# A change to a kernel

A Trainium2 kernel in Tile. Each change is traced through the code before it is run; then its result is given, and at the end why.

## The inputs

From the reference program:

~~~python
D_MODEL = 2048
BATCH = 1
SEQ = 256
DEPTH = 2
MIX_WIDTH = 2048
CONV_WIDTH = 1024
CONV_KERNEL = 31
MOBA_HEADS = 8
MOBA_HEAD_DIM = 128
MOBA_WIDTH = MOBA_HEADS * MOBA_HEAD_DIM
MOBA_BLOCK = 256
MOBA_TOPK = 3
MOBA_QCHUNK = 32
EVEN_IN = 3 * CONV_WIDTH + 4 * MOBA_WIDTH
DSA_HEADS = 16
DSA_HEAD_DIM = 128
DSA_WIDTH = DSA_HEADS * DSA_HEAD_DIM
Q_LORA = 512
KV_LORA = 256
IDX_HEADS = 16
IDX_DIM = 64
DSA_TOPK_MAX = 256
DSA_QCHUNK = 128
ODD_IN = Q_LORA + KV_LORA + IDX_DIM + IDX_HEADS + DSA_WIDTH
N_EVEN = (DEPTH + 1) // 2
N_ODD = DEPTH // 2
EPS = 1e-6
DEPTH_2 = 1
N_DN_HEADS = 8
DN_HEAD_DIM = 128
DN_WIDTH = N_DN_HEADS * DN_HEAD_DIM
N_FOURIER_GROUPS = 8
FOURIER_GROUP_DIM = 128
FOURIER_WIDTH = N_FOURIER_GROUPS * FOURIER_GROUP_DIM
CONV_WIDTH_2 = 5
CHUNK = 64
D_FF = 4 * D_MODEL
N_BRANCHES = 2
SPLIT_SIZES = (DN_WIDTH, DN_WIDTH, DN_WIDTH, DN_WIDTH, FOURIER_WIDTH, 4 * N_DN_HEADS, N_BRANCHES * D_MODEL)
IN_WIDTH = int(sum(SPLIT_SIZES))
def setup_inputs(seed=0):
    out = dict(first_inputs(seed))
    for name, value in second_inputs(seed + 1).items():
        if name != "x":
            out[name + "_2"] = value
    return out
def setup_inputs(seed=0):
    import zlib
    import numpy as np
    out = dict(_drawn_inputs(seed))
    spreads = {}
    factors = {'even_norm': 7.755,
     'even_b_glu': 8.0,
     'even_b_dw': 6.25,
     'even_conv_ln_g': 8.0,
     'even_conv_ln_b': 8.0,
     'even_b_pw': 7.255,
     'odd_norm': 4.294,
     'odd_q_norm': 5.846,
     'odd_kv_norm': 8.0,
     'odd_ik_ln_g': 5.805,
     'odd_ik_ln_b': 6.809,
     'g_mix_2': 4.341,
     'g_dn_head_2': 22.498,
     'g_mlp_2': 12.021,
     'g_final_2': 8.425}
    for name, (base, spread) in spreads.items():
        noise = np.random.default_rng([zlib.crc32(name.encode()), seed]).standard_normal(out[name].shape)
        drawn = base * np.exp(spread * noise) if base else spread * noise
        out[name] = jnp.asarray(drawn.astype(out[name].dtype))
    for name, factor in factors.items():
        out[name] = (out[name] * factor).astype(out[name].dtype)
    return out
~~~

## The kernel

This version passes the check below. Parts that the changes do not touch are left out, as marked.

~~~python
import math
from functools import partial
from contextlib import ExitStack
import numpy as np
import concourse.bass as bass
import concourse.tile as tile
from concourse import mybir
from concourse._compat import with_exitstack
F32 = mybir.dt.float32
F32R = mybir.dt.float32r
BF16 = mybir.dt.bfloat16
AF = mybir.ActivationFunctionType
ALU = mybir.AluOpType
AX = mybir.AxisListType
PSUM = bass.MemoryType.PSUM
P = 128
T = 256
D = 2048
EPS = 1e-6
EPS2 = 128 * EPS * EPS
NEG = -1e30
GONE = -3e38
RK, RB = 2, 5
WK, WB = 2, 3
PACE = 1.4
DB = 7
PACE2 = 0.57
Y1, Y2 = 8, 8
ORD = ((0, 1, 2, 3), (4, 5, 6, 7, 8, 9))
COLS = [
    ("even_norm", 16), ("b_glu", 16), ("b_dw", 8), ("ln_g", 8), ("ln_b", 8), ("b_pw", 8),
    ("odd_norm", 16), ("q_norm", 4), ("kv_norm", 2), ("ik_g", 1), ("ik_b", 1),
    ("final_norm", 16), ("g_mix", 16), ("g_mlp", 16), ("g_head", 1), ("w_dw", 248), ("conv_w", 120),
]
COL_AT = {}
_n = 0
for _k, _w in COLS:
    COL_AT[_k] = (_n, _w)
    _n += _w
NCOLS = _n
@with_exitstack
def body(ctx: ExitStack, tc: tile.TileContext, I, out, stop=None, dbg=None):
    nc = tc.nc
    cst = ctx.enter_context(tc.tile_pool(name="cst", bufs=1))
    wp = ctx.enter_context(tc.tile_pool(name="wp", bufs=3))
    act = ctx.enter_context(tc.tile_pool(name="act", bufs=4))
    tmp = ctx.enter_context(tc.tile_pool(name="tmp", bufs=2))
    pan = ctx.enter_context(tc.tile_pool(name="pan", bufs=2, space=PSUM))
    pms = ctx.enter_context(tc.tile_pool(name="pms", bufs=4, space=PSUM))
    g0 = cst.tile([P, 16], F32, name="g0")
    with tc.high_priority():
        nc.sync.dma_start(g0, I["cols"][:, 0:16])
    cols = cst.tile([P, NCOLS], F32, name="cols")
    nc.gpsimd.dma_start(cols, I["cols"])
    kons = cst.tile([P, 128 + 384], F32, name="kons")
    nc.gpsimd.dma_start(kons, I["kons"])
    ident = kons[:, 0:128]
    cmask = kons[:, 128:512]
    ones = cst.tile([P, P], F32, name="ones")
    nc.vector.memset(ones, 1.0)
    eps = cst.tile([P, 1], F32, name="eps")
    nc.vector.memset(eps, EPS)
    eps2 = cst.tile([P, 1], F32, name="eps2")
    nc.vector.memset(eps2, EPS2)
    def col(name, j, n=1):
        o, _ = COL_AT[name]
        return cols[:, o + j : o + j + n]
    blk = ExitStack()
    b1 = blk.enter_context(tc.tile_pool(name="b1", bufs=1))
    xres = b1.tile([P, 2, D], F32, name="xres")
    def ms(name, tag="ms"):
        return pms.tile([P, 512], F32, name=name, tag=tag, bufs=2)
    def mb(name):
        return ms(name, "mb")
    def ps_panel(name):
        return pan.tile([P, 2, 512], F32, name=name, tag="pan")
    aside, due = [], [0.0]
    def split_w(raw, nk, ncol, name):
        with tc.high_priority():
            hi = wp.tile([P, WK, 512], F32R, name=f"wh_{name}", tag="wh", bufs=WB)
            lo = wp.tile([P, WK, 512], F32R, name=f"wl_{name}", tag="wl", bufs=WB)
            h, l = hi[:, :nk, :ncol], lo[:, :nk, :ncol]
            nc.scalar.copy(h, raw)
            sub = nc.vector.tensor_sub(l, raw, h.bitcast(F32))
        if aside:
            with tc.issue_after(sub.ins):
                due[0] += PACE * nk
                while aside and due[0] >= 1:
                    due[0] -= 1
                    aside.pop(0)()
        if behind:
            with tc.issue_after(sub.ins):
                run_behind(PACE2 * nk)
        return h, l
    behind, paid = [], [0.0]
    def run_behind(us=None):
        paid[0] += us or 0
        while behind and (us is None or paid[0] > 0):
            try:
                paid[0] -= next(behind[0])
            except StopIteration:
                behind.pop(0)
        if not behind:
            paid[0] = 0.0
    def finish_aside():
        while aside:
            aside.pop(0)()
    uid = [0]
    here = [b1]
    def gemm(W, c0, ncol, kts, xs, mode, ps, before=None):
        n = len(kts)
        at = 0
        rk = 2 if before else RK
        for s in range(0, n, rk):
            grp = kts[s : s + rk]
            uid[0] += 1
            if before and s % 4 == 0:
                before(s // 4)
            with tc.high_priority():
                raw = wp.tile([P, RK, 512], F32, name=f"wr_{uid[0]}", tag="wr", bufs=RB)
                nc.sync.dma_start(
                    raw[:, : len(grp), :ncol],
                    W[grp[0] * P : (grp[-1] + 1) * P, c0 : c0 + ncol].rearrange(
                        "(k p) c -> p k c", p=P
                    ),
                )
            for u in range(0, len(grp), WK):
                sub = grp[u : u + WK]
                wh, wl = split_w(raw[:, u : u + len(sub), :ncol], len(sub), ncol, f"{uid[0]}_{u}")
                for k, kt in enumerate(sub):
                    xh, xl = xs(kt)
                    first, last = at == 0, at == n - 1
                    at += 1
                    if mode == "A":
                        for tt in range(2):
                            o = ps[:, tt, :ncol]
                            t0, t1 = tt * P, (tt + 1) * P
                            nc.tensor.matmul(o, xh[:, t0:t1], wh[:, k, :], start=first, stop=False)
                            nc.tensor.matmul(o, xh[:, t0:t1], wl[:, k, :], start=False, stop=False)
                            nc.tensor.matmul(o, xl[:, t0:t1], wh[:, k, :], start=False, stop=last)
                    else:
                        for j in range((ncol + P - 1) // P):
                            m = min(P, ncol - j * P)
                            o = ps[:m, j // 2, (j % 2) * T : (j % 2 + 1) * T]
                            c = slice(j * P, j * P + m)
                            st = first and j % 2 == 0
                            nc.tensor.matmul(o, wh[:, k, c], xh, start=st, stop=False, skip_group_check=True)
                            nc.tensor.matmul(o, wh[:, k, c], xl, start=False, stop=False, skip_group_check=True)
                            nc.tensor.matmul(o, wl[:, k, c], xh, start=False, stop=last, skip_group_check=True)
    def panel_pair(name, dt=F32R, tag="x"):
        h = act.tile([P, 4, T], dt, name=f"{name}h", tag=f"{tag}h")
        l = act.tile([P, 4, T], dt, name=f"{name}l", tag=f"{tag}l")
        return h, l
    def lookup(pairs):
        return lambda kt: (pairs[kt // 4][0][:, kt % 4, :], pairs[kt // 4][1][:, kt % 4, :])
    def split(hi, lo, src):
        nc.scalar.copy(hi, src)
        nc.vector.tensor_sub(lo, src, hi.bitcast(F32))
    def rsqrt_of(o, ss, n, add=EPS):
        uid[0] += 1
        w = ss.shape[1]
        pool = here[0] if w > 2 else tmp
        a = pool.tile([P, w], F32, name=f"rs_{uid[0]}", tag=f"rs{w}", bufs=1 if w > 2 else 2)
        nc.scalar.activation(o, ss, AF.Abs_reciprocal_sqrt, scale=1.0 / n, bias=eps if add == EPS else eps2)
        nc.vector.scalar_tensor_tensor(a, ss, n * add, o, ALU.add, ALU.mult)
        nc.vector.scalar_tensor_tensor(a, a, -0.5 / n, o, ALU.mult, ALU.mult)
        nc.vector.scalar_tensor_tensor(o, a, 1.5, o, ALU.add, ALU.mult)
    def row_bcast(r, name):
        rb = cst.tile([P, 512], F32, name=name, tag="rbc", bufs=2)
        ps = ms(f"{name}_ps")
        for tt in range(2):
            dg = tmp.tile([P, P], F32, name=f"{name}_dg{tt}", tag="dg")
            nc.vector.tensor_scalar(dg, ident, r[:, tt : tt + 1], None, op0=ALU.mult)
            nc.tensor.matmul(ps[:, tt * P : (tt + 1) * P], ones, dg, start=True, stop=True)
        nc.scalar.copy(rb[:, 0:T], ps[:, 0:T])
        nc.scalar.copy(rb[:, T : 2 * T], ps[:, 0:T])
        return rb
    def mul_rows(o, ps, rb):
        with tc.high_priority():
            nc.vector.tensor_tensor(
                o.rearrange("p (a b) t -> p a (b t)", a=2), ps, rb[:, None, :].to_broadcast([P, 2, 512]), op=ALU.mult
            )
# ... lines 183 to 199 left out
    def attend(name, qT, kT, v0, v1, bias, scale):
# ... lines 201 to 203 left out
        S = b1.tile([P, 384], F32, name=f"{name}_S", tag="att_s", bufs=2)
        nc.vector.tensor_add(S, s[:, 0:384], bias)
        m = b1.tile([P, 8], F32, name=f"{name}_m", tag="att_m", bufs=2)
        cut = (slice(0, 128), slice(128, 384))
        for tt in range(2):
            nc.vector.tensor_reduce(m[:, tt : tt + 1], S[:, cut[tt]], AX.X, ALU.max)
# ... lines 210 to 221 left out
        PT = b1.tile([P, 384], F32, name=f"{name}_PT", tag="att_p", bufs=2)
# ... lines 223 to 227 left out
    def out_proj(W, kts, xs, name, gain, res, old=None):
        old = old or (lambda tt, p: res[:, tt, p * 512 : (p + 1) * 512])
        ss = cst.tile([P, 2, 4], F32, name=f"{name}_ss", tag="ss", bufs=2)
        pairs = []
        for p in range(4):
            ps = ps_panel(f"{name}_{p}")
            gemm(W, p * 512, 512, kts, xs, "A", ps)
            c = slice(p * 512, (p + 1) * 512)
            for tt in range(2):
                nc.vector.tensor_add(res[:, tt, c], ps[:, tt, :], old(tt, p))
                sq = tmp.tile([P, 512], BF16, name=f"{name}_sq{p}{tt}", tag="sq")
                nc.scalar.activation(sq, res[:, tt, c], AF.Square, accum_out=ss[:, tt, p : p + 1])
            pr = panel_pair(f"{name}_x{p}")
            transposed_pair(pr, [res[:, 0, c], res[:, 1, c]], gain, 4 * p, 4)
            pairs.append(pr)
        return pairs, ss
    def rstd_of(ss, name, n=D):
        t = cst.tile([P, 2], F32, name=f"{name}_sum", tag="rsum", bufs=2)
        r = cst.tile([P, 2], F32, name=f"{name}_r", tag=f"{name}_r")
        nc.vector.tensor_reduce(t, ss, AX.X, ALU.add)
        rsqrt_of(r, t, n)
        return r
    def done(name, srcs):
        if stop == name:
            for o, s in srcs:
                nc.sync.dma_start(o, s)
            return True
        return False
    start = ExitStack()
    e0 = start.enter_context(tc.tile_pool(name="ev0", bufs=1))
    xp = []
    acc = e0.tile([P, 4, T], F32, name="sumsq")
    def load_x(p):
        raw = e0.tile([P, 4, T], F32, name=f"xraw{p}", tag="xraw", bufs=4)
        pr = panel_pair(f"x0_{p}")
        with tc.high_priority():
            nc.sync.dma_start(raw, I["xT"][:, 4 * p : 4 * p + 4, :])
            for j in range(4):
                g = g0[:, 4 * p + j : 4 * p + j + 1]
                nc.scalar.activation(pr[0][:, j, :], raw[:, j, :], AF.Copy, scale=g)
                nc.vector.scalar_tensor_tensor(
                    pr[1][:, j, :], raw[:, j, :], g, pr[0][:, j, :].bitcast(F32), ALU.mult, ALU.subtract
                )
        xp.append(pr)
        if p == 0:
            nc.scalar.activation(acc, raw, AF.Square)
        else:
            sq = e0.tile([P, 4, T], F32, name=f"xsq{p}", tag="xsq", bufs=2)
            nc.scalar.activation(sq, raw, AF.Square)
            nc.gpsimd.tensor_add(acc, acc, sq)
    K16 = list(range(16))
    xs = lookup(xp)
# ... lines 280 to 284 left out
    rb = cst.tile([P, 512], F32, name="ev_rb", tag="rbc", bufs=2)
    rsqrt_of(rb[:, 0:T], ps[:, 0:T], D)
    nc.scalar.copy(rb[:, T : 2 * T], rb[:, 0:T])
    rt = cst.tile([P, 2], F32, name="ev_rt")
# ... lines 289 to 294 left out
    with tc.tile_pool(name="ev", bufs=2) as ev:
        W = I["even_w_in"]
        u, cacc = [], []
        def tap(o, i, w):
            nc.vector.scalar_tensor_tensor(o, i, col("w_dw", w), o, ALU.mult, ALU.add)
        for p in range(2):
            ps = ps_a0 if p == 0 else ps_panel(f"aval{p}")
            if p:
                gemm(W, p * 512, 512, K16, xs, "B", ps)
            uv = ev.tile([P, 4, T], F32, name=f"u{p}", tag="u")
# ... lines 305 to 307 left out
            sg = ev.tile([P, 4, T], F32, name=f"sg{p}", tag="sg", bufs=1)
# ... lines 309 to 311 left out
            for j in range(4):
                nc.vector.scalar_tensor_tensor(
                    uv[:, j, :], uv[:, j, :], col("b_glu", 4 * p + j), sg[:, j, :], ALU.add, ALU.mult
                )
            u.append(uv)
            ca = ev.tile([P, 4, T], F32, name=f"ca{p}", tag="ca")
            for j in range(4):
# ... lines 319 to 322 left out
            for s in range(1, 31):
                for j in range(4):
                    aside.append(partial(tap, ca[:, j, s:], uv[:, j, : T - s], (4 * p + j) * 31 + 30 - s))
            cacc.append(ca)
        q, k, v, ag = [], [], [], []
        for lst, c0, nm in ((q, 3072, "q"), (k, 4096, "k")):
            for p in range(2):
                ps = ps_panel(f"e{nm}{p}")
                gemm(W, c0 + p * 512, 512, K16, xs, "B", ps)
                t = ev.tile([P, 4, T], F32, name=f"e{nm}_{p}", tag=f"e{nm}")
                mul_rows(t, ps, rb)
                lst.append(t)
        for p in range(2):
            ps = ps_panel(f"ev{p}")
            gemm(W, 5120 + p * 512, 512, K16, xs, "A", ps)
            t = ev.tile([P, 2, 512], F32, name=f"ev_{p}", tag="evv")
            for tt in range(2):
                nc.scalar.activation(t[:, tt, :], ps[:, tt, :], AF.Copy, scale=rt[:, tt : tt + 1])
            v.append(t)
        for tt in range(2):
            tc.keep_in_program_order(nc.sync.dma_start(xres[:, tt, :], I["x"][tt * P : (tt + 1) * P, :]))
# ... lines 344 to 350 left out
        for p in range(2):
            ps = ps_panel(f"agate{p}")
            gemm(W, 2048 + p * 512, 512, K16, xs, "B", ps)
            t = ev.tile([P, 4, T], F32, name=f"ag_{p}", tag="ag")
            mul_rows(t, ps, rb)
            nc.scalar.activation(t, t, AF.Silu)
            ag.append(t)
        finish_aside()
        cps = ms("ln_mu")
        for c in range(8):
            nc.tensor.matmul(cps[:, 0:T], ones, cacc[c // 4][:, c % 4, :], start=c == 0, stop=c == 7)
        mu = ev.tile([P, T], F32, name="ln_mu_sb", tag="mu", bufs=1)
# ... lines 363 to 370 left out
        rl = ev.tile([P, T], F32, name="ln_r", tag="mu", bufs=1)
        rsqrt_of(rl, vps[:, 0:T], 1024)
        cp = []
        for p in range(2):
# ... lines 375 to 380 left out
            ch = ev.tile([P, 4, T], F32R, name=f"ch{p}", tag="ek")
            cl = ev.tile([P, 4, T], F32R, name=f"cl{p}", tag="u")
            split(ch, cl, ca)
            cp.append((ch, cl))
        yp = [None] * 4
        for p in range(2):
            ps = ps_panel(f"bgate{p}")
            gemm(W, 6144 + p * 512, 512, K16, xs, "B", ps)
            t = ev.tile([P, 4, T], F32, name=f"bg_{p}", tag="sg", bufs=1)
# ... lines 390 to 392 left out
            yp[2 + p] = panel_pair(f"y0_{2 + p}", tag="y")
            split(*yp[2 + p], q[p])
        cs = lookup(cp)
        for p in range(2):
# ... lines 397 to 403 left out
            yp[p] = panel_pair(f"y0_{p}", tag="y")
            split(*yp[p], ag[p])
    xp, ss = out_proj(I["even_w_out"], K16[8:] + K16[:8], lookup(yp), "eo", lambda kt: col("odd_norm", kt), xres)
    if done("x1", [(out[tt * P : (tt + 1) * P, :], xres[:, tt, :]) for tt in range(2)]):
# ... lines 408 to 412 left out
    with tc.tile_pool(name="od", bufs=2) as od:
        W = I["odd_w_in"]
        ps = ps_panel("cq")
        gemm(W, 0, 512, K16, xs, "A", ps)
        st = od.tile([P, 24], F32, name="od_st", tag="st", bufs=1)
        def rms_scale(ps, c0, n, at):
            for tt in range(2):
                sq = tmp.tile([P, 512], BF16, name=f"lsq{at}{tt}", tag="sq")
                nc.scalar.activation(
                    sq[:, :n], ps[:, tt, c0 : c0 + n], AF.Square, scale=rt[:, tt : tt + 1],
                    accum_out=st[:, at + tt : at + tt + 1],
                )
            rsqrt_of(st[:, at + 2 : at + 4], st[:, at : at + 2], n)
            nc.vector.tensor_mul(st[:, at + 2 : at + 4], st[:, at + 2 : at + 4], rt)
            return st[:, at + 2 : at + 4]
        r = rms_scale(ps, 0, 512, 0)
        lat = od.tile([P, 2, 512], F32, name="cqn", tag="ok")
        for tt in range(2):
            nc.vector.tensor_scalar(lat[:, tt, :], ps[:, tt, :], r[:, tt : tt + 1], None, op0=ALU.mult)
        cqp = (od.tile([P, 4, T], F32R, name="cqh", tag="cqh", bufs=1),
               od.tile([P, 4, T], F32R, name="cql", tag="cql", bufs=1))
# ... lines 434 to 437 left out
        lat2 = od.tile([P, 2, 384], F32, name="ckvn", tag="ov")
        for tt in range(2):
            nc.vector.tensor_scalar(lat2[:, tt, 0:256], ps[:, tt, 0:256], r[:, tt : tt + 1], None, op0=ALU.mult)
        kvp = (od.tile([P, 2, T], F32R, name="kvh", tag="kvh", bufs=1),
               od.tile([P, 2, T], F32R, name="kvl", tag="kvl", bufs=1))
        iw = od.tile([P, 2, 16], F32, name="iw", tag="iw", bufs=1)
# ... lines 444 to 465 left out
        ikT = od.tile([P, T], F32, name="ikT", tag="ikT", bufs=1)
# ... lines 467 to 470 left out
        for p in range(2):
            ps = ps_panel(f"iq{p}")
            gemm(I["odd_w_iq"], p * 512, 512, [0, 1, 2, 3], cqs, "B", ps)
            t = od.tile([P, 4, T], F32, name=f"iq_{p}", tag="oq")
            nc.scalar.copy(t.rearrange("p (a b) t -> p a (b t)", a=2), ps)
            iq.append(t)
        sc = od.tile([P, 384], F32, name="sc", tag="sc", bufs=1)
        for h in range(16):
            t = iq[h // 8][:, (h % 8) // 2, :]
            b = (h % 2) * 64
            ps = (ms if h % 2 else mb)(f"ix{h}")
            nc.tensor.matmul(ps[:, 0:128], t[b : b + 64, 0:128], ikT[b : b + 64, 0:128], start=True, stop=True)
            nc.tensor.matmul(ps[:, 128:384], t[b : b + 64, 128:256], ikT[b : b + 64, :], start=True, stop=True)
            rl = b1.tile([P, 384], F32, name=f"rl{h}", tag="att_s", bufs=2)
            nc.scalar.activation(rl, ps[:, 0:384], AF.Relu)
            prev = cmask if h == 0 else sc
            for tt, c in ((0, slice(0, 128)), (1, slice(128, 384))):
                nc.vector.scalar_tensor_tensor(
                    sc[:, c], rl[:, c], iw[:, tt, h : h + 1], prev[:, c], ALU.mult, ALU.add
                )
        m8 = od.tile([P, 2, 8], F32, name="m8", tag="m8", bufs=1)
        for _ in range(8):
            for tt, c in ((0, slice(0, 128)), (1, slice(128, 384))):
                nc.vector.max(out=m8[:, tt, :], in_=sc[:, c])
                nc.vector.match_replace(out=sc[:, c], in_to_replace=m8[:, tt, :], in_values=sc[:, c], imm_value=GONE)
# ... lines 496 to 498 left out
        for p in range(4):
            ps = ps_panel(f"og{p}")
            gemm(W, 848 + p * 512, 512, K16, xs, "B", ps)
            t = od.tile([P, 4, T], F32, name=f"og_{p}", tag="sg", bufs=4)
            mul_rows(t, ps, rb)
            nc.scalar.activation(t, t, AF.Silu)
            sg.append(t)
        yp = []
        for p in range(4):
            ps = ps_panel(f"oq{p}")
            gemm(I["odd_w_qb"], p * 512, 512, [0, 1, 2, 3], cqs, "B", ps)
            q = od.tile([P, 4, T], F32, name=f"oq_{p}", tag="oq")
# ... lines 511 to 513 left out
            k = od.tile([P, 4, T], F32, name=f"ok_{p}", tag="ok")
# ... lines 515 to 517 left out
            v = od.tile([P, 2, 512], F32, name=f"ov_{p}", tag="ov")
            nc.scalar.copy(v, ps)
            pr = panel_pair(f"y1_{p}", tag="y")
            for j in range(4):
                o = attend(
# ... lines 523 to 525 left out
                nc.vector.tensor_mul(sg[p][:, j, :], o, sg[p][:, j, :])
                split(pr[0][:, j, :], pr[1][:, j, :], sg[p][:, j, :])
            yp.append(pr)
    mid = blk.enter_context(tc.tile_pool(name="mid", bufs=1))
    fnb = mid.tile([P, D], F32, name="fnb")
    nc.gpsimd.dma_start(fnb, I["final_norm"].partition_broadcast(P))
    fgm = cst.tile([P, 16], F32, name="fgm")
    nc.vector.tensor_mul(fgm, col("final_norm", 0, 16), col("g_mix", 0, 16))
# ... lines 534 to 537 left out
    dr = ctx.enter_context(tc.tile_pool(name="dr", bufs=1, space=bass.MemoryType.DRAM))
    x2d = dr.tile([P, 2, D], F32, name="x2d")
    rf = rstd_of(ss, "fin1")
    ss = cst.tile([P, 2, 4], F32, name="x2_ss", tag="ss", bufs=2)
    for p in range(4):
        c = slice(p * 512, (p + 1) * 512)
        for tt in range(2):
            nc.vector.scalar_tensor_tensor(xres[:, tt, c], xres[:, tt, c], rf[:, tt : tt + 1], fnb[:, c], ALU.mult, ALU.mult)
            sq = tmp.tile([P, 512], BF16, name=f"x2_sq{p}{tt}", tag="sq")
            nc.scalar.activation(sq, xres[:, tt, c], AF.Square, accum_out=ss[:, tt, p : p + 1])
        nc.gpsimd.dma_start(x2d[:, :, c], xres[:, :, c])
    r2 = rstd_of(ss, "mix")
    rt = cst.tile([P, 2], F32, name="b2_rt")
# ... lines 551 to 554 left out
    gated = dr.tile([8, P, 4, T], F32, name="gated")
    zd = dr.tile([2, P, 4, T], F32, name="zd")
    with tc.tile_pool(name="b2", bufs=1) as b2:
        here[0] = b2
        W = I["w_in_2"]
        k2 = b2.tile([P, 896], F32, name="k2")
        nc.gpsimd.dma_start(k2, I["kons2"][:, 0:896])
        tri = [k2[:, 0:384], k2[:, 384:768]]
        lv = [k2[:, 768:832], k2[:, 832:896]]
        k2r = b2.tile([P, 6, P], F32R, name="k2r")
        stage = b2.tile([P, 512], F32, name="k2_in", tag="ef", bufs=2)
        nc.gpsimd.dma_start(stage, I["kons2"][:, 896:1408])
        nc.scalar.copy(k2r[:, 0:4, :].rearrange("p a c -> p (a c)"), stage)
        nc.scalar.copy(k2r[:, 4, :], ones)
        nc.scalar.copy(k2r[:, 5, :], ident)
        strict, after = [k2r[:, 0, :], k2r[:, 1, :]], [k2r[:, 2, :], k2r[:, 3, :]]
        ones_r, ident_r = k2r[:, 4, :], k2r[:, 5, :]
        B, GS = 32, P * P + P
        scr = [dr.tile([16 * GS], F32, name=f"scr{i}") for i in range(3)]
        as_mats = lambda t: t.rearrange("(g e) -> g e", e=GS)[:, 0 : P * P].rearrange("g (p c) -> p g c", c=P)
        as_blocks = lambda t: t.rearrange("(n e) -> n e", e=GS // 4)[:, 0 : B * P].rearrange("n (j c) -> n j c", c=P)[:, :, 0:B]
        zero = b2.tile([P, 4, T], F32, name="zero", tag="pre", bufs=2).rearrange("p a t -> p (a t)")
        nc.gpsimd.memset(zero, 0.0)
        for t in scr[1:]:
            for c0 in range(0, 16 * GS // P, 688):
                nc.gpsimd.dma_start(t.rearrange("(p c) -> p c", p=P)[:, c0 : c0 + 688], zero[:, 0:688])
        adt = b2.tile([P, 32], F32, name="adt")
        nc.gpsimd.dma_start(adt, I["adt"].partition_broadcast(P))
        lnb = b2.tile([P, 2, 16], F32, name="lnb")
        dech = b2.tile([P, 2, 16], F32R, name="dech")
        decl = b2.tile([P, 2, 16], F32, name="decl")
        def ef(name, shape=(P, 512), dt=F32):
            return b2.tile(list(shape), dt, name=name, tag="ef", bufs=2)
        def de(name, shape=(P, 512)):
            return b2.tile(list(shape), F32, name=name, tag="de", bufs=4)
        def dslot(name, dt=F32):
            return b2.tile([P, 4, T], dt, name=name, tag="d", bufs=DB)
        def projected(c0, name):
            ps = ps_panel(name)
            gemm(W, c0, 512, K16, xs, "B", ps)
            pre = b2.tile([P, 4, T], F32, name=f"{name}_pre", tag="pre", bufs=2)
            mul_rows(pre, ps, rb)
            return pre
        def convolved(c0, ft0, name):
            pre = projected(c0, name)
            cv = dslot(f"{name}_cv")
            for j in range(4):
                nc.scalar.activation(cv[:, j, :], pre[:, j, :], AF.Copy, scale=col("conv_w", (ft0 + j) * 5 + 2))
            for s in (0, 1, 3, 4):
                o = s - 2
                a, b = max(0, -o), T - max(0, o)
                for j in range(4):
                    nc.vector.scalar_tensor_tensor(
                        cv[:, j, a:b], pre[:, j, a + o : b + o], col("conv_w", (ft0 + j) * 5 + s), cv[:, j, a:b],
                        ALU.mult, ALU.add,
                    )
            nc.scalar.activation(cv, cv, AF.Silu)
            return cv
        def decays():
# ... lines 614 to 621 left out
            w = b2.tile([P, 6, 2, 32], F32, name="soft")
# ... lines 623 to 636 left out
            ea = b2.tile([P, 16], F32, name="ealog")
# ... lines 638 to 640 left out
            )
            split(dech, decl, c[:, :, 0:16])
        def delta(hf, q, k, v):
            n = f"d{hf}"
            yt = lambda name, tag: act.tile([P, 4, T], F32, name=name, tag=tag)
# ... lines 646 to 655 left out
            kn = b2.tile([P, 4, 8], F32, name=f"{n}_kn", tag="kn", bufs=2)
# ... lines 657 to 665 left out
            V = dslot(f"{n}_V").rearrange("p a (b c) -> p (a b c)", b=2).rearrange("p (t f) -> p t f", t=2)
            for tt in range(2):
# ... lines 668 to 670 left out
                for h in range(4):
                    c = slice(h * P, (h + 1) * P)
                    nc.scalar.activation(V[:, tt, c], ps[:, c], AF.Copy, scale=w[:, 4 * tt + h : 4 * tt + h + 1])
                yield 1.0
            Rd = [b2.tile([P, 4, 384], F32, name=f"{n}_R{d}", tag="R", bufs=2) for d in range(2)]
            Aw = [b2.tile([P, 4, 384], F32, name=f"{n}_A{d}", tag="A", bufs=2) for d in range(2)]
            diag = [Rd[0][:, :, 128:384], Rd[1][:, :, 0:256]]
            diag = [t.rearrange("p h (u c) -> p h u c", u=2) for t in diag]
            off = [Rd[0][:, :, 0:128], Rd[1][:, :, 256:384]]
            cuts = ((slice(0, 256), slice(256, 384)), (slice(0, 128), slice(128, 384)))
            for h in range(4):
                G = de(f"{n}_G{h}")
                H = de(f"{n}_H{h}")
                for t, o in ((k, G), (q, H)):
# ... lines 685 to 690 left out
                    for jt in range(2):
                        c = slice(jt * T, (jt + 1) * T)
                        nc.scalar.activation(o[:, c], ps[:, c], AF.Copy, scale=s_[:, 4 * jt + h : 4 * jt + h + 1])
                    yield 0.6
                for d in range(2):
                    hd = d * 8 + 4 * hf + h
                    cut = cuts[d]
                    gm = []
                    for w in (dech.bitcast(F32), decl):
                        g = b2.tile([P, 384], F32R, name=f"{n}_gm{h}{d}{len(gm)}", tag="gm", bufs=3)
                        for tt in range(2):
                            nc.scalar.activation(g[:, cut[tt]], tri[d][:, cut[tt]], AF.Copy, scale=w[:, tt, hd : hd + 1])
                        gm.append(g)
                        yield 0.5
                    ps = mb(f"{n}_D{h}{d}")
                    far, at, dg = (
                        (slice(256, 384), slice(0, 128), slice(128, 384)) if d == 0
                        else (slice(0, 128), slice(256, 384), slice(0, 256))
                    )
                    for g in gm:
                        nc.tensor.matmul(ps[:, 0:384], strict[d], g, start=g is gm[0], stop=False, skip_group_check=True)
                    for g in gm:
                        nc.tensor.matmul(ps[:, at], ones_r, g[:, far], start=False, stop=False, skip_group_check=True)
                    nc.tensor.matmul(
# ... lines 715 to 717 left out
                    F = de(f"{n}_F{h}{d}", (P, 384))
                    for tt in range(2):
                        nc.scalar.activation(F[:, cut[tt]], ps[:, cut[tt]], AF.Exp, bias=lnb[:, tt, hd : hd + 1])
                    c = slice(d * P, d * P + 384)
                    nc.vector.tensor_mul(Rd[d][:, h, :], F, G[:, c])
                    nc.vector.tensor_mul(Aw[d][:, h, :], F, H[:, c])
                    yield 0.7
            o = dslot(f"{n}_o")
            nc.scalar.activation(o, q, AF.Square, scale=(P * EPS) ** 0.5)
            yield 1.0
            mats = [as_mats(t) for t in scr]
            for d in range(2):
                for u in range(2):
                    nc.gpsimd.dma_start(mats[0][:, d * 8 + u : (d + 1) * 8 : 2, :], diag[d][:, :, u, :])
            flat = lambda t: t.rearrange("p a t -> p (a t)")
            N, S, U = flat(yt(f"{n}_N", "yh")), flat(yt(f"{n}_S", "yl")), flat(yt(f"{n}_U", "yh"))
            sq3 = lambda t, a=0, b=64: t[a:b, :].rearrange("p (j i) -> p j i", j=B)
            nc.gpsimd.dma_start(sq3(N, 0, 32), as_blocks(scr[0])[0:32])
            nc.gpsimd.dma_start(sq3(U, 32, 64), as_blocks(scr[0])[32:64])
            nc.vector.tensor_copy(sq3(N, 32, 64), sq3(U, 32, 64).rearrange("p j i -> p i j"))
            nc.gpsimd.memset(S[0:64, :], 0.0)
            nc.gpsimd.memset(S[0:64, 0 : B * B : B + 1], 1.0)
            yield Y1
            N3, S3, U3 = sq3(N), sq3(S), sq3(U)
# ... lines 742 to 749 left out
            for t, lo, hi in ((scr[1], S, U), (scr[2], U, S)):
                nc.gpsimd.dma_start(as_blocks(t)[0:32], sq3(lo, 0, 32))
                nc.gpsimd.dma_start(as_blocks(t)[32:64], sq3(hi, 32, 64))
            yield 1.1
            X, Tr = [], []
            for d in range(2):
                for lst, m, tag in ((X, mats[1], "yh"), (Tr, mats[2], "yl")):
                    t = flat(yt(f"{n}_{tag}{d}", tag)).rearrange("p (g c) -> p g c", c=P)
                    nc.gpsimd.dma_start(t, m[:, d * 8 : (d + 1) * 8, :])
                    lst.append(t)
            yield Y2
            four = lambda t: t.rearrange("p (g c) -> p g c", c=P)
            eight = lambda t: t.rearrange("p (g c) -> p g c", c=64)
            pairs_ = lambda t: t.rearrange("p g (w x c) -> p g w x c", w=2, x=2)
            for d in range(2):
# ... lines 765 to 771 left out
                Z = flat(yt(f"{n}_Z{d}", "yl")).rearrange("p (g c) -> p g c", c=P)
                nc.gpsimd.memset(pairs_(Z)[:, :, :, 1 - x, :], 0.0)
                nc.vector.tensor_tensor(
                    pairs_(Z)[:, :, :, x, :], eight(zp).rearrange("p g (w c) -> p g w c", w=2),
# ... lines 776 to 779 left out
                for g in range(8):
                    nc.tensor.matmul(
                        eight(xp_)[:, g, :], Z[:, g, :], pairs_(X[d])[:, g, :, 1 - x, :], start=True, stop=True
                    )
                s, a0 = slice(64 * d, 64 * d + 64), (0, 96)[d]
                tp_ = mb(f"{n}_tz{d}")
                t8 = tp_[:, 0:256].rearrange("p (g c) -> p g c", c=32)
# ... lines 787 to 791 left out
                v4 = pairs_(X[d])[:, :, :, 1 - x, :]
                nc.vector.tensor_tensor(v4, v4, eight(xp_).rearrange("p g (w c) -> p g w c", w=2), op=ALU.subtract)
                yield 1.0
                r = slice(64 * (1 - d), 64 * (1 - d) + 64)
                zp = mb(f"{n}_z2{d}")
                for g in range(8):
                    nc.tensor.matmul(
                        eight(zp)[r, g, :], R8(g)[s, r], Tr[d][s, g, s], start=True, stop=True
                    )
                Z2 = flat(yt(f"{n}_Y{d}", "yl")).rearrange("p (g c) -> p g c", c=P)
                nc.scalar.copy(Z2[r, :, 0:64], eight(zp)[r])
                yield 0.5
                xp_ = mb(f"{n}_x2{d}")
                for g in range(8):
                    nc.tensor.matmul(
                        eight(xp_)[s, g, :], Z2[r, g, 0:64], X[d][r, g, r], start=True, stop=True
                    )
                nc.vector.tensor_tensor(X[d][s, :, r], X[d][s, :, r], eight(xp_)[s], op=ALU.subtract)
                yield 0.6
            Ws = []
            for d in range(2):
                ws = [None, None]
                for step in range(2):
                    tt = step if d == 0 else 1 - step
                    src = V[:, tt, :]
                    if step:
                        yp_ = mb(f"{n}_y{d}")
                        for h in range(4):
                            nc.tensor.matmul(
                                four(yp_)[:, h, :], off[d][:, h, :], four(ws[1 - tt])[:, h, :], start=True, stop=True
                            )
                        src = ef(f"{n}_v{d}")
                        nc.vector.tensor_tensor(src, V[:, tt, :], yp_, op=ALU.subtract)
                        yield 0.6
                    wp_ = mb(f"{n}_w{d}{tt}")
                    for h in range(4):
                        nc.tensor.matmul(
                            four(wp_)[:, h, :], X[d][:, 2 * h + tt, :], src[:, h * P : (h + 1) * P], start=True, stop=True
                        )
                    ws[tt] = de(f"{n}_W{d}{tt}")
                    nc.scalar.copy(ws[tt], wp_)
                    yield 0.5
                Ws.append(ws)
            for a in range(2):
                ps = mb(f"{n}_O{a}")
                for e in range(2):
                    h = 2 * a + e
                    oc = ps[:, e * T : (e + 1) * T]
                    o0, o1 = oc[:, 0:128], oc[:, 128:256]
                    jobs = (
                        (0, 0, o1, Aw[0][:, h, 0:128]),
                        (0, 0, o0, Aw[0][:, h, 128:256]),
                        (0, 1, o1, Aw[0][:, h, 256:384]),
                        (1, 0, o0, Aw[1][:, h, 0:128]),
                        (1, 1, o1, Aw[1][:, h, 128:256]),
                        (1, 1, o0, Aw[1][:, h, 256:384]),
                    )
                    for i, (d, tt, dst, rhs) in enumerate(jobs):
                        nc.tensor.matmul(
                            dst, Ws[d][tt][:, h * P : (h + 1) * P], rhs, start=e == 0 and i == 0, stop=i == 5,
                            skip_group_check=True,
                        )
                sq = ef(f"{n}_osq{a}")
                nc.scalar.activation(sq, ps, AF.Square, scale=P ** -0.5)
                yield 0.6
                sp = mb(f"{n}_oss{a}")
                nc.tensor.matmul(sp, ones, sq, start=True, stop=False)
                nc.tensor.matmul(
                    sp, ones, o[:, 2 * a : 2 * a + 2, :].rearrange("p a t -> p (a t)"), start=False, stop=True
                )
                r = ef(f"{n}_or{a}")
                rsqrt_of(r, sp, 1, EPS2)
                nc.vector.scalar_tensor_tensor(
                    o[:, 2 * a : 2 * a + 2, :].rearrange("p a t -> p (a t)"), ps, col("g_head", 0), r, ALU.mult, ALU.mult
                )
                yield 2.6
            os_.append(o)
        def gate(p):
            g = projected(5152 + p * 512, f"g{p}")
            nc.scalar.activation(g, g, AF.Sigmoid)
            nc.gpsimd.dma_start(gated[p], g)
        def zgate(p):
            z = projected(3072 + p * 512, f"z{p}")
            nc.scalar.activation(z, z, AF.Silu)
            nc.gpsimd.dma_start(zd[p], z)
        os_ = []
        for hf in range(2):
            q = convolved(hf * 512, 4 * hf, f"q{hf}")
            k = convolved(1024 + hf * 512, 8 + 4 * hf, f"k{hf}")
            v = convolved(2048 + hf * 512, 16 + 4 * hf, f"v{hf}")
            if hf == 0:
                decays()
            behind.append(delta(hf, q, k, v))
            for p in ORD[hf]:
                (gate if p < 8 else lambda p: zgate(p - 8))(p)
        run_behind()
        dft = []
        for nm, tag, b, c in (("t", "A", 2, slice(0, 1024)), ("d", "gm", 3, slice(1024, 1280))):
            n = c.stop - c.start
            src = b2.tile([P, n], F32, name=f"dft_{nm}", tag="pre", bufs=2)
            nc.gpsimd.dma_start(src, I["dft"][:, c])
            pr = [b2.tile([P, n], F32R, name=f"dft_{nm}{i}", tag=tag, bufs=b) for i in range(2)]
            split(*pr, src)
            dft.append(pr)
        def thrice(o, a, b, start, stop):
            nc.tensor.matmul(o, a[0], b[0], start=start, stop=False)
            nc.tensor.matmul(o, a[0], b[1], start=False, stop=False)
            nc.tensor.matmul(o, a[1], b[0], start=False, stop=stop)
        def fourier(p, f):
            pr = (dslot(f"fr{p}h", F32R), dslot(f"fr{p}l", F32R))
            for g in range(4):
                xc = ms(f"xc{p}{g}")
                X2 = [ef(f"X2{p}{g}{i}", dt=F32R) for i in range(2)]
                for tt in range(2):
                    c = slice(tt * T, (tt + 1) * T)
                    thrice(xc[:, c], [t[:, g, tt * P : (tt + 1) * P] for t in f], dft[1], True, True)
                    r = rt[:, tt : tt + 1]
                    nc.scalar.activation(X2[0][:, c], xc[:, c], AF.Copy, scale=r)
                    nc.vector.scalar_tensor_tensor(X2[1][:, c], xc[:, c], r, X2[0][:, c].bitcast(F32), ALU.mult, ALU.subtract)
                fo = mb(f"fo{p}{g}")
                for i in range(4):
                    c = slice(i * P, (i + 1) * P)
                    thrice(
                        fo[:, 0:T], [t[:, c] for t in X2], [t[:, i * T : (i + 1) * T] for t in dft[0]], i == 0, i == 3
                    )
                split(pr[0][:, g, :], pr[1][:, g, :], fo[:, 0:T])
            frp.append(pr)
        fs, frp, opp = [], [], []
        for p in range(2):
            ps = ps_panel(f"f{p}")
            gemm(W, 4096 + p * 512, 512, K16, xs, "B", ps)
            f = [b2.tile([P, 4, T], F32R, name=f"f{p}_{i}", tag=("R", "pre")[p], bufs=2) for i in range(2)]
            a, b = (t.rearrange("p (a b) t -> p a (b t)", a=2) for t in f)
            split(a, b, ps)
            fs.append(f)
        fourier(0, fs[0])
        for p in range(2):
            z = act.tile([P, 4, T], F32, name=f"z{p}_back", tag="yh")
            nc.sync.dma_start(z, zd[p])
            nc.vector.tensor_mul(os_[p], os_[p], z)
            pr = panel_pair(f"op{p}")
            split(*pr, os_[p])
            opp.append(pr)
        yp = []
        for p in range(4):
            t = []
            for i, (w, pairs, nm) in enumerate((("w_dn_up_2", opp, "a"), ("w_fourier_2", frp, "f"))):
                ps = ps_panel(f"y{nm}{p}")
                gemm(I[w], p * 512, 512, list(range(8)), lookup(pairs), "B", ps)
                if (p, i) == (0, 0):
                    fourier(1, fs[1])
                g = b2.tile([P, 4, T], F32, name=f"gb{nm}{p}", tag="pre", bufs=2)
                nc.sync.dma_start(g, gated[4 * i + p])
                nc.vector.tensor_tensor(
                    g.rearrange("p (a b) t -> p a (b t)", a=2), ps, g.rearrange("p (a b) t -> p a (b t)", a=2), op=ALU.mult
                )
                t.append(g)
            nc.vector.tensor_add(t[0], t[0], t[1])
            pr = panel_pair(f"y2_{p}", tag="y")
            split(*pr, t[0])
            yp.append(pr)
        if stop == "mix":
            return
    mp = ctx.enter_context(tc.tile_pool(name="mp", bufs=1))
    xres = mp.tile([P, 2, D], F32, name="xres2")
    def old_x(tt, p):
        if tt == 0:
            old_x.t = mp.tile([P, 2, 512], F32, name=f"x2_{p}", tag="x2", bufs=2)
            nc.sync.dma_start(old_x.t, x2d[:, :, p * 512 : (p + 1) * 512])
        return old_x.t[:, tt, :]
    xp, ss = out_proj(I["w_o_2"], K16, lookup(yp), "wo", lambda kt: col("g_mlp", kt), xres, old_x)
    if done("x3", [(out[tt * P : (tt + 1) * P, :], xres[:, tt, :]) for tt in range(2)]):
        return
    xs = lookup(xp)
    rm = rstd_of(ss, "mlp")
    rm2 = cst.tile([P, 2], F32, name="rm2")
    nc.vector.tensor_mul(rm2, rm, rm)
    def up(g, p):
        n = f"u{g}{p}"
        ps = ps_panel(n)
        gemm(I["w_mlp_up_2"], (4 * g + p) * 512, 512, K16, xs, "B", ps)
        r = mp.tile([P, 4, T], F32, name=f"{n}_r", tag="relu", bufs=2)
        nc.scalar.activation(r.rearrange("p (a b) t -> p a (b t)", a=2), ps, AF.Relu)
        nc.vector.tensor_mul(r, r, r)
        if g % 2 == 0:
            pr = panel_pair(n, tag="y")
        else:
            pr = (mp.tile([P, 4, T], F32R, name=f"{n}h", tag="hh", bufs=4),
                  mp.tile([P, 4, T], F32R, name=f"{n}l", tag="hl", bufs=4))
        split(*pr, r)
        return pr
    fs = cst.tile([P, 2, 4], F32, name="fs", tag="ss", bufs=2)
    def down(g, p, hs):
        ps = ps_panel(f"dn{g}{p}")
        base = 16 * g
        gemm(I["w_mlp_down_2"], p * 512, 512, [base + i for i in range(16)], lambda kt: hs(kt - base), "A", ps)
        c = slice(p * 512, (p + 1) * 512)
        for tt in range(2):
            nc.vector.scalar_tensor_tensor(
                xres[:, tt, c], ps[:, tt, :], rm2[:, tt : tt + 1], xres[:, tt, c], ALU.mult, ALU.add
            )
            if g == 3:
                sq = tmp.tile([P, 512], BF16, name=f"fsq{p}{tt}", tag="sq")
                nc.scalar.activation(sq, xres[:, tt, c], AF.Square, accum_out=fs[:, tt, p : p + 1])
    cur = [up(0, p) for p in range(4)]
    for g in range(4):
        nxt = []
        for p in range(4):
            if g < 3:
                nxt.append(up(g + 1, p))
            down(g, p, lookup(cur))
        cur = nxt
    r = rstd_of(fs, "last")
    for p in range(4):
        c = slice(p * 512, (p + 1) * 512)
        gb = mp.tile([P, 512], F32, name=f"gf_bc{p}", tag="gf", bufs=4)
        nc.gpsimd.dma_start(gb, I["g_final"][c].partition_broadcast(P))
        for tt in range(2):
            nc.vector.scalar_tensor_tensor(xres[:, tt, c], xres[:, tt, c], r[:, tt : tt + 1], gb, ALU.mult, ALU.mult)
            nc.sync.dma_start(out[tt * P : (tt + 1) * P, c], xres[:, tt, c])
def _consts():
    ident = np.eye(P)
    i = np.arange(P)[:, None]
    j = np.arange(256)[None, :]
    m0 = np.where(j[:, :128] <= i, 0.0, NEG)
    m1 = np.where(j <= i + 128, 0.0, NEG)
    kons = np.concatenate([ident, m0, m1], axis=1)
    c = np.arange(P)[None, :]
    iu, il, one = (i <= c) * 1.0, (i >= c) * 1.0, np.ones((P, P))
    half = np.arange(64)[None, :] // 32 * 2
    l0, l1 = (i // 32 == half + 1) * 1.0, (i // 32 == half) * 1.0
# ... lines 1023 to 1031 left out
    angd = 2 * np.pi * (np.outer(d, d) % P) / P
    dft = np.concatenate([ct[0], st[0], ct[1], st[1], np.cos(angd), np.sin(angd)], axis=1)
    return {k: np.ascontiguousarray(v, dtype=np.float32) for k, v in (("kons", kons), ("kons2", kons2), ("dft", dft))}
def layouts(inp):
    a = {k: np.asarray(v) for k, v in inp.items()}
# ... lines 1037 to 1063 left out
def kernel(**inputs):
# ... lines 1065 to 1068 left out
    aps = {
        k: nc.dram_tensor(f"in_{k}", v.shape, mybir.dt.from_np(v.dtype), kind="ExternalInput").ap()
        for k, v in arrays.items()
    }
    out = nc.dram_tensor("out_0", (1, T, D), F32, kind="ExternalOutput").ap()
# ... lines 1074 to 1078 left out
~~~

## The check

Each version is built for the chip and then run in the instruction-level simulator with its race detector on. The run must end, and the outputs must be finite and agree with the reference within bounds. A version can fail by a data race, a semaphore race, a deadlock, NaN or inf, wrong values, a read of memory that it has not written, or a refusal by the build. The simulator fills memory that was never written with NaN and refuses most reads of bytes that still belong to an earlier tile. Tile gives a tile its slot at its first write; tiles of one tag take their slots in the order in which the code first writes them, while other ready work may be reordered; a deadlock over slots is found when the kernel is built.

## Change 1, to the kernel above

~~~diff
--- before.py
+++ after.py
@@ -24,7 +24,7 @@
 WK, WB = 2, 3
 PACE = 1.4
 DB = 7
-PACE2 = 0.57
+PACE2 = 0.45
 Y1, Y2 = 8, 8
 ORD = ((0, 1, 2, 3), (4, 5, 6, 7, 8, 9))
 COLS = [
@@ -884,15 +884,6 @@
             behind.append(delta(hf, q, k, v))
             for p in ORD[hf]:
                 (gate if p < 8 else lambda p: zgate(p - 8))(p)
-        run_behind()
-        dft = []
-        for nm, tag, b, c in (("t", "A", 2, slice(0, 1024)), ("d", "gm", 3, slice(1024, 1280))):
-            n = c.stop - c.start
-            src = b2.tile([P, n], F32, name=f"dft_{nm}", tag="pre", bufs=2)
-            nc.gpsimd.dma_start(src, I["dft"][:, c])
-            pr = [b2.tile([P, n], F32R, name=f"dft_{nm}{i}", tag=tag, bufs=b) for i in range(2)]
-            split(*pr, src)
-            dft.append(pr)
         def thrice(o, a, b, start, stop):
             nc.tensor.matmul(o, a[0], b[0], start=start, stop=False)
             nc.tensor.matmul(o, a[0], b[1], start=False, stop=False)
@@ -920,10 +911,22 @@
         for p in range(2):
             ps = ps_panel(f"f{p}")
             gemm(W, 4096 + p * 512, 512, K16, xs, "B", ps)
-            f = [b2.tile([P, 4, T], F32R, name=f"f{p}_{i}", tag=("R", "pre")[p], bufs=2) for i in range(2)]
+            if p:
+                f = [b2.tile([P, 4, T], F32R, name=f"f{p}_{i}", tag="pre", bufs=2) for i in range(2)]
+            else:
+                f = [dslot(f"f{p}_{i}", F32R) for i in range(2)]
             a, b = (t.rearrange("p (a b) t -> p a (b t)", a=2) for t in f)
             split(a, b, ps)
             fs.append(f)
+        run_behind()
+        dft = []
+        for nm, tag, b, c in (("t", "A", 2, slice(0, 1024)), ("d", "gm", 3, slice(1024, 1280))):
+            n = c.stop - c.start
+            src = b2.tile([P, n], F32, name=f"dft_{nm}", tag="R", bufs=2)
+            nc.gpsimd.dma_start(src, I["dft"][:, c])
+            pr = [b2.tile([P, n], F32R, name=f"dft_{nm}{i}", tag=tag, bufs=b) for i in range(2)]
+            split(*pr, src)
+            dft.append(pr)
         fourier(0, fs[0])
         for p in range(2):
             z = act.tile([P, 4, T], F32, name=f"z{p}_back", tag="yh")
~~~

### Trace

1. Hunks, in order.
   - `PACE2` goes from 0.57 to 0.45, so less of `delta` is emitted per weight split. No buffer changes.
   - `run_behind()` and the `dft` block leave their place before `thrice`.
   - For p=0, `f` moves from tag "R" to `dslot` (tag "d", bufs 7). For p=1 it stays in "pre" (bufs 2).
   - `run_behind()` and the `dft` block return after the two f gemms. `src` moves from "pre" to "R".

2. Budget. With `before` unset, `RK = 2`, so a 16-tile gemm makes 8 splits with nk=2. Each adds 0.9, which gives 7.2 per gemm. `delta(0)` is appended after v0. It then receives gates 0..3 and the q1, k1, v1 gemms: 7 × 7.2 = 50.4.

3. Printed yields of `delta`: V 2 × 1.0 = 2.0; G/H 4 × 2 × 0.6 = 4.8; gm/F 8 × (0.5+0.5+0.7) = 13.6; after `o` 1.0, so 21.4 up to that point. Then Y1 8, 1.1, Y2 8; the d loop 2 × 2.1 = 4.2; Ws 3.2; the outputs 2 × 3.2 = 6.4. The sum is 52.3 plus any yields in lines left out. So `delta(0)` may run past the append of `delta(1)`. `next(behind[0])` keeps them sequential, and only `StopIteration` pops.

4. Does the slower pace starve tag "d" at q1, k1, v1? q0, k0, v0, V0, o0, q1, k1 make seven; v1 is the eighth. The printed lines last read k and q in the G/H matmuls and in `nc.scalar.activation(o, q, AF.Square...)`, with v feeding V earlier. Those lie at about 20.4 of printed cost, while 43.2 is spent before the v1 gemm begins. q0, k0, v0 are therefore read out in code before v1's first write.

5. Can `f0_0`, `f0_1` be asked for while too much is live? Before their split, six gates and the f0 gemm add another 50.4, for 100.8 in all. Two deltas up to o1 cost 52.3 + 20.4 = 72.7 in printed yields. That leaves 28 units for unseen yields, which likely fit in it. So V1 and o1 come first in code, and q1, k1, v1 are finished with. Live at f0: o0, V1, o1, f0_0, f0_1, five of seven.

6. Does `fourier(0)` overfill "d"? Its `fr0h`, `fr0l` come after `run_behind()`, so V1 is dead. Live: o0, o1, f0 two, fr0 two, six. At `fourier(1)`: fr0 two, fr1 two; o0 and o1 have been read by `split(*pr, os_[p])`, and f0 by `fourier(0)`. It fits. A fixed rotation would put an fr tile on o0 in the old code too, but the slots come from the free ones.

7. Tag "pre". The f1 pair takes both slots after the z gates' last reads, stored to `zd`. Could `src` or `gb` block on it? `src` now uses "R"; `gb` is first written after `fourier(1, fs[1])` at (0, 0), which is f1's last reader. No printed line of `delta` takes "pre", so the drained remainder does not need it.

8. Tag "R". Rd[0], Rd[1] of `delta(1)` are read last through `off[d]` in the Ws loop. `run_behind()` emits all of that before `src`. `src` needs 1024 then 256 floats; the slot is 4 × 384 = 1536. "A" and "gm" hold dft halves after Aw's and g's last reads, likewise emitted before. No growth: every tag keeps its slot count and maximum size.

9. Late names: the generator now runs while `p`, `ps`, `f`, `a`, `b`, `fs` are rebound in the body. Printed `delta` lines assign `ps` locally, give `sq3` its a and b as defaults, and read only fixed names such as `scr`, `tri`, `strict`, `dech`. `rt`, read in `fourier`, is unchanged. `frp` is set before the first call.

10. Operands and banks. `split(a, b, ps)` still reads PSUM on Scalar and Vector into F32R; `dslot` accepts the dtype, as for fr. `delta` uses "mb" PSUM banks and the f gemms "pan", so the overlap has the form it had with the gates. DRAM `scr` reuse stays in code order and Tile draws those dependencies. `zd` and `gated` are written before they are read.

11. First reads of `dft`: both entries are appended before `fourier(0, fs[0])`, `src` is loaded by DMA before its split, and slices t[:, i*T:(i+1)*T] reach 1024. Each byte has a writer.

12. Forecast: the riskiest new access is the f0 pair in tag "d" while `delta(1)` is unfinished. The order of code in step 5 closes it: o1 precedes, and q1, k1, v1 are read out by then. Unseen yields are the remaining doubt. The version should pass.

Verdict before the run: it passes the check (chance of passing: 88 in 100).

### Result

The version passed the check.

## Why change 1 passed

A near version deadlocked:

~~~text
DeadlockException: Deadlock detected!
Tile dft_t_13879 (needed by I-13880, InstDMACopy from kernel.py::923) is waiting for a slot of tag 'pre' of pool 'b2' (bufs=2); all of that tag's slots are held by f1_0_13630, f1_1_13631.
Tile wh_443_0_14350 (needed by I-14352, InstTensorCopy from kernel.py::83) is waiting for a slot of tag 'wh' of pool 'wp' (bufs=3); all of that tag's slots are held by wh_440_0_14260, wh_441_0_14290, wh_442_0_14320.
Tile wr_448_14511 (needed by I-14512, InstDMACopy from kernel.py::121) is waiting for a slot of tag 'wr' of pool 'wp' (bufs=5); all of that tag's slots are held by wr_443_14348, wr_444_14387, wr_445_14417, wr_446_14447, wr_447_14477.
[cut]
~~~

From that version to this one:

~~~diff
--- before.py
+++ after.py
@@ -912,5 +912,8 @@
             ps = ps_panel(f"f{p}")
             gemm(W, 4096 + p * 512, 512, K16, xs, "B", ps)
-            f = [b2.tile([P, 4, T], F32R, name=f"f{p}_{i}", tag=("R", "pre")[p], bufs=2) for i in range(2)]
+            if p:
+                f = [b2.tile([P, 4, T], F32R, name=f"f{p}_{i}", tag="pre", bufs=2) for i in range(2)]
+            else:
+                f = [dslot(f"f{p}_{i}", F32R) for i in range(2)]
             a, b = (t.rearrange("p (a b) t -> p a (b t)", a=2) for t in f)
             split(a, b, ps)
@@ -920,5 +923,5 @@
         for nm, tag, b, c in (("t", "A", 2, slice(0, 1024)), ("d", "gm", 3, slice(1024, 1280))):
             n = c.stop - c.start
-            src = b2.tile([P, n], F32, name=f"dft_{nm}", tag="pre", bufs=2)
+            src = b2.tile([P, n], F32, name=f"dft_{nm}", tag="R", bufs=2)
             nc.gpsimd.dma_start(src, I["dft"][:, c])
             pr = [b2.tile([P, n], F32R, name=f"dft_{nm}{i}", tag=tag, bufs=b) for i in range(2)]
~~~

The tight place is the slot cycle between `f` and `dft`. Both f1 tiles hold both "pre" slots until `fourier(1, fs[1])`, whose `thrice` calls read `dft`. `dft` in turn needs `src` loaded first. In the near version `src` had tag "pre", and the message names exactly that: `dft_t_13879` waits for "pre", held by `f1_0_13630` and `f1_1_13631`. The `wh` and `wr` waits are likely knock-on stalls of later gemms; the message is cut.

The line `src = b2.tile([P, n], F32, name=f"dft_{nm}", tag="R", bufs=2)` breaks the cycle. It works only because f0 left "R" as well: f0 is last read in `fourier(0, fs[0])`, so two f0 tiles in "R" would block `src` there in the same way (not run). With `dslot`, the earlier "R" holders are Rd[0] and Rd[1] of `delta(1)`, and `run_behind()` emits their readers before `src`.

Tag "d" carries the extra pair: at `fourier(0)` o0, o1, two f0 and two fr0 tiles make six of `DB = 7`.

In the kernel before the change, the `dft` block stood before the f gemms, so `src` in "pre" met no f1 tile. The message shows the slots still held by the f1 tiles; that a slot is held until its tile's last reader is the rule inferred from it.

On a chip. No chip run of this version is shown, and a pass in the simulator leaves that open.

The trace in hindsight. The forecast was right. Steps 7 and 8 decide it: 7 sees f1 fill "pre" until `fourier(1, fs[1])` and `src` moved away, 8 finds only Rd tiles before `src` in "R". Step 8 does not say that f0 leaving "R" is what makes this true. The recount agrees: 7.2 per gemm, 50.4 before `delta(1)` and 100.8 up to f0's split, 52.3 printed yields, 72.7 up to o1, six of seven "d" slots. Steps 4 and 5 rest in part on yields in left-out lines of `delta`; the pass settles that those did not cause a deadlock. Step 12 ranks the f0 pair in "d" first, while the near run broke on `src` in "pre", which step 7 had closed.

To carry over. When a constant's load is moved below tiles whose only readers need that constant, check that its staging tile shares no full tag with those tiles, and that the tag it moves to is freed by readers emitted before it.
